# A change to a kernel

A Trainium2 kernel in Tile. Each change is traced through the code before it is run; then its result is given, and at the end why.

## The inputs

From the reference program:

~~~python
D_MODEL = 1024
BATCH = 1
SEQ = 256
DEPTH = 1
PLE_DIM = 256
LRU_WIDTH = D_MODEL
LRU_BLOCKS = 8
LRU_BLOCK = LRU_WIDTH // LRU_BLOCKS
CONV_WIDTH = 4
LRU_C = 8.0
LRU_A_MIN = 0.9
LRU_A_MAX = 0.999
GLA_HEADS = 4
GLA_DK = D_MODEL // 2 // GLA_HEADS
GLA_DV = D_MODEL // GLA_HEADS
GLA_RANK = 16
GLA_TAU = 16.0
GLA_CHUNK = 64
N_EXPERTS = 32
TOP_K = 4
D_FF = D_MODEL
SWIGLU_LIMIT = 7.0
SWIGLU_ALPHA = 1.702
MOE_BLOCK = 128
LN_EPS = 1e-5
RMS_EPS = 1e-5
DEEPNORM_ALPHA = (2.0 * DEPTH) ** 0.25
DEEPNORM_BETA = (8.0 * DEPTH) ** -0.25
IN_WIDTHS = [LRU_WIDTH, LRU_WIDTH, GLA_HEADS * GLA_DK, GLA_HEADS * GLA_DK,
             GLA_HEADS * GLA_DV, GLA_HEADS * GLA_DV, GLA_RANK, D_MODEL, D_MODEL]
IN_TOTAL = int(sum(IN_WIDTHS))
IN_SPLITS = [int(s) for s in np.cumsum(IN_WIDTHS)[:-1]]
kernel_name = "hybrid_rglru_gla_moe_deepnorm_ple"
_first_inputs = setup_inputs
~~~

The reference program's inputs, by name, type and shape:

~~~text
x: float32 [1, 256, 1024]
p: float32 [1, 1, 256, 256]
w_in: float32 [1, 1024, 7184]
conv_w: float32 [1, 4, 1024]
conv_b: float32 [1, 1024]
lru_w_r: float32 [1, 8, 128, 128]
lru_b_r: float32 [1, 1024]
lru_w_i: float32 [1, 8, 128, 128]
lru_b_i: float32 [1, 1024]
lru_lambda: float32 [1, 1024]
gla_w_gate: float32 [1, 16, 512]
gla_b_gate: float32 [1, 512]
gla_norm_g: float32 [1, 256]
w_out: float32 [1, 1024, 1024]
ln1_g: float32 [1, 1024]
ln1_b: float32 [1, 1024]
w_router: float32 [1, 1024, 32]
b_router: float32 [1, 32]
w_up: float32 [1, 32, 1024, 2048]
b_up: float32 [1, 32, 2048]
w_down: float32 [1, 32, 1024, 1024]
b_down: float32 [1, 32, 1024]
ln2_g: float32 [1, 1024]
ln2_b: float32 [1, 1024]
w_ple: float32 [1, 256, 1024]
w_ple_gate: float32 [1, 1024, 1024]
b_ple_gate: float32 [1, 1024]
~~~

## The kernel

This version passes the check below.

~~~python
from contextlib import ExitStack
import concourse.bass as bass
import concourse.tile as tile
from concourse import mybir
from concourse._compat import with_exitstack
from concourse.masks import make_identity
F32 = mybir.dt.float32
F32R = mybir.dt.float32r
BF = mybir.dt.bfloat16
I32 = mybir.dt.int32
U32 = mybir.dt.uint32
AF = mybir.ActivationFunctionType
OP = mybir.AluOpType
PSUM = bass.MemoryType.PSUM
T, D, KD = 256, 1024, 8
H, NE, C = 4, 32, 64
ALPHA = 2.0 ** 0.25
EPS = 1e-5
LIM = 7.0
OFF = 16384.0
COLS = {"xa": 0, "ga": 1024, "q": 2048, "k": 2560, "v": 3072, "go": 4096, "ma": 5136, "mb": 6160}
class Slots:
    def __init__(self, pool, n):
        self.pool, self.free, self.keep, self.held = pool, list(range(n)), 0, {}
    def take(self, name, shape=(2048,), dtype=F32, kept=True):
        if kept:
            self.keep -= 1
        assert self.free, (name, self.keep, list(self.held))
        i = self.free.pop(0)
        self.held[name] = i
        t = self.pool.tile([128, 2048], dtype, name=name, tag=f"slot{i}", bufs=1)
        if len(shape) == 1:
            return t
        letters = "abcd"[:len(shape)]
        return t.rearrange(f"p ({' '.join(letters)}) -> p {' '.join(letters)}", **dict(zip(letters, shape)))
class Stream:
    def __init__(self, nc, slots):
        self.nc, self.slots, self.items, self.next, self.tiles = nc, slots, [], 0, {}
    def add(self, key, src, shape):
        self.items.append((key, src, shape))
    def pump(self, upto=1 << 30):
        while self.next < min(upto, len(self.items)) and len(self.slots.free) > self.slots.keep:
            key, src, shape = self.items[self.next]
            t = self.slots.take("_".join(map(str, key)), shape, kept=False)
            h = shape[0] // 2 if self.next == 0 else shape[0]
            for i in range(0, shape[0], h):
                self.nc.sync.dma_start(t[:, i:i + h], src[:, i:i + h])
            self.tiles[key] = t
            self.next += 1
    def get(self, key):
        return self.tiles[key]
    def done(self, key):
        del self.tiles[key]
        self.give("_".join(map(str, key)))
    def give(self, *names, keep=0):
        self.slots.keep += keep
        for name in names:
            self.slots.free.append(self.slots.held.pop(name))
        self.pump()
@with_exitstack
def hybrid_layer(ctx, tc, x, p, w_in, conv_w, conv_b, lru_w_r, lru_b_r, lru_w_i, lru_b_i, lru_lambda,
                 gla_w_gate, gla_b_gate, gla_norm_g, w_out, ln1_g, ln1_b, w_router, b_router,
                 w_up, b_up, w_down, b_down, ln2_g, ln2_b, w_ple, w_ple_gate, b_ple_gate, out, dbg=None):
    nc = tc.nc
    V, A, G, PE, SP = nc.vector, nc.scalar, nc.gpsimd, nc.tensor, nc.sync
    NS, PLE = 22, 28
    cp = ctx.enter_context(tc.tile_pool(name="cp", bufs=1))
    slots = Slots(ctx.enter_context(tc.tile_pool(name="slots", bufs=1)), NS)
    ps = ctx.enter_context(tc.tile_pool(name="ps", bufs=1, space=PSUM))
    ctx.enter_context(tc.manual_schedule())
    def dump(name, ap):
        if dbg is not None and name in dbg:
            SP.dma_start(dbg[name], ap)
    def pt(tag, shape, name):
        return ps.tile(shape, F32, name=name, tag=tag, bufs={"a": 4, "b": 2, "c": 2}[tag])
    st = Stream(nc, slots)
    take, give = slots.take, st.give
    PIECES = [(n, i) for n, m in (("xa", 4), ("q", 2), ("k", 2), ("v", 4), ("ga", 4), ("ma", 4), ("go", 4)) for i in range(m)]
    PIECES += [("mb", 0), ("mb", 1), ("wo", 0), ("mb", 2), ("wo", 1), ("mb", 3), ("wo", 2), ("wo", 3)]
    w_in_v = w_in[0].rearrange("(k p) c -> p k c", p=128)
    w_out_v = w_out[0].rearrange("(k p) c -> p k c", p=128)
    for n, i in PIECES:
        if n == "wo":
            st.add((n, i), w_out_v[:, 2 * i:2 * i + 2, :], (2, 1024))
        else:
            c0 = COLS[n] + 256 * i
            st.add((n, i), w_in_v[:, :, c0:c0 + 256], (8, 256))
    order = []
    for e in range(NE + 1):
        ups = [] if e == NE else [(("up", e, k), w_up[0, e].rearrange("(k p) c -> p k c", p=128)[:, k:k + 1, :], (1, 2048)) for k in range(KD)]
        dns = [] if e == 0 else [(("dn", e - 1, q), w_down[0, e - 1].rearrange("(q p j) c -> p q j c", p=128, j=2)[:, q, :, :], (2, 1024)) for q in range(4)]
        order += ups[:3] + dns + ups[3:]
        if e == PLE - 1:
            order.append((("ple", 0), w_ple[0].rearrange("(k p) c -> p k c", p=128), (2, 1024)))
    wpg = w_ple_gate[0].rearrange("(k p) c -> p k c", p=128)
    for i in range(4):
        order.append((("pg", i), wpg[:, 2 * i:2 * i + 2, :], (2, 1024)))
    for item in order:
        st.add(*item)
    X = cp.tile([128, 2, D], F32, name="X")
    ident = cp.tile([128, 128], F32, name="ident")
    parT = cp.tile([128, 128], F32, name="parT")
    parTB = cp.tile([128, 128], F32, name="parTB")
    wrt = cp.tile([128, KD, NE], F32, name="wrt")
    bub = cp.tile([128, 2048], BF, name="bub")
    bd = cp.tile([128, D], F32, name="bd")
    iota64 = cp.tile([128, 2, C], F32, name="iota64")
    iota32 = cp.tile([128, NE], F32, name="iota32")
    tri = cp.tile([128, 128], F32, name="tri")
    ones = cp.tile([128, 128], F32, name="ones")
    epsc = cp.tile([128, 1], F32, name="epsc")
    fold = cp.tile([128, NE], F32, name="fold")
    foldb = cp.tile([128, NE], BF, name="foldb")
    csb = cp.tile([128, 2, NE], F32, name="csb")
    xh = take("xh", (KD, T), F32R, kept=False)
    xl = take("xl", (KD, T), F32R, kept=False)
    gw = take("gw", (2, 8, 128), kept=False)
    wr, wi = gw[:, 0], gw[:, 1]
    slots.keep = 6 + 8
    c1 = ctx.enter_context(ExitStack())
    p1 = c1.enter_context(tc.tile_pool(name="p1", bufs=1, side="right"))
    c3 = c1.enter_context(ExitStack())
    p3 = c3.enter_context(tc.tile_pool(name="p3", bufs=1, side="right"))
    par = p3.tile([128, 128], F32, name="par")
    parB = p3.tile([128, 128], F32, name="parB")
    wglr = p3.tile([128, KD, 16], F32, name="wglr")
    wglh = p3.tile([128, KD, 16], F32R, name="wglh")
    wgll = p3.tile([128, KD, 16], F32R, name="wgll")
    wgt = bd[0:16, 0:512]
    mk = p3.tile([128, 6, C], I32, name="mk")
    eye64 = p3.tile([128, C], F32, name="eye64")
    ii = p3.tile([128, C], I32, name="ii")
    jj = p3.tile([128, C], I32, name="jj")
    gt = p3.tile([128, C], I32, name="gt")
    for t in range(2):
        SP.dma_start(X[:, t, :], x[0, t * 128:(t + 1) * 128, :])
    V.memset(par, 0.0)
    V.memset(parB, 0.0)
    V.memset(ones, 1.0)
    V.memset(epsc, EPS)
    make_identity(nc, ident)
    G.iota(ii, pattern=[[1, C]], base=0, channel_multiplier=0)
    G.iota(jj, pattern=[[0, C]], base=0, channel_multiplier=1)
    ROWS = {}
    r0 = 0
    early = ("cw", "cb", "br", "bi", "lam", "bg")
    for name, src, n in (("cw", conv_w[0].rearrange("k (b c) -> (k b) c", c=128), 32),
                         ("cb", conv_b.rearrange("o (b c) -> (o b) c", c=128), 8),
                         ("br", lru_b_r.rearrange("o (b c) -> (o b) c", c=128), 8),
                         ("bi", lru_b_i.rearrange("o (b c) -> (o b) c", c=128), 8),
                         ("lam", lru_lambda.rearrange("o (b c) -> (o b) c", c=128), 8),
                         ("bg", gla_b_gate.rearrange("o (b c) -> (o b) c", c=128), 4),
                         ("ng", gla_norm_g.rearrange("o (b c) -> (o b) c", c=128), 2),
                         ("g1", ln1_g.rearrange("o (b c) -> (o b) c", c=128), 8),
                         ("b1", ln1_b.rearrange("o (b c) -> (o b) c", c=128), 8),
                         ("g2", ln2_g.rearrange("o (b c) -> (o b) c", c=128), 8),
                         ("b2", ln2_b.rearrange("o (b c) -> (o b) c", c=128), 8)):
        ROWS[name] = r0
        r0 += n
        if name in early:
            A.dma_start(par[r0 - n:r0, :], src)
        else:
            if name == "ng":
                r0 = ROWS[name] = 0
                r0 = n
            G.dma_start(parB[r0 - n:r0, :], src)
    st.pump(2)
    SP.dma_start(wr, lru_w_r[0].rearrange("b c d -> c b d"))
    SP.dma_start(wi, lru_w_i[0].rearrange("b c d -> c b d"))
    st.pump(3)
    SP.dma_start(wglr, w_in_v[:, :, 5120:5136])
    SP.dma_start(wgt, gla_w_gate[0])
    st.pump()
    G.memset(tri, 1.0)
    G.affine_select(out=tri, in_=tri, compare_op=OP.is_gt, fill=0.0, base=0, pattern=[[1, 128]], channel_multiplier=-1)
    G.iota(iota64, pattern=[[0, 2], [1, C]], base=-int(OFF), channel_multiplier=0, allow_small_or_imprecise_dtypes=True)
    G.iota(iota32, pattern=[[1, NE]], base=0, channel_multiplier=0, allow_small_or_imprecise_dtypes=True)
    V.tensor_scalar(jj, jj, 63, None, op0=OP.bitwise_and)
    V.tensor_tensor(gt, ii, jj, op=OP.is_gt)
    V.tensor_tensor(eye64, ii, jj, op=OP.is_equal)
    V.tensor_tensor(ii, ii, jj, op=OP.bitwise_xor)
    for lv in range(6):
        V.tensor_scalar(jj, ii, lv, None, op0=OP.logical_shift_right)
        V.scalar_tensor_tensor(mk[:, lv, :], jj, 1, gt, op0=OP.is_equal, op1=OP.mult)
    V.tensor_tensor(fold, ident[:, 0:32], ident[:, 32:64], op=OP.add)
    V.tensor_tensor(fold, fold, ident[:, 64:96], op=OP.add)
    V.tensor_tensor(fold, fold, ident[:, 96:128], op=OP.add)
    V.tensor_copy(foldb, fold)
    yb = vv = FF = None
    def take_yb():
        nonlocal yb
        yb = take("yb", (8, T))
    def take_vv():
        nonlocal vv
        vv = take("vv", (2, D))
    def take_FF():
        nonlocal FF
        FF = take("FF", (H, 4, 128))
        G.memset(FF, 0.0)
    def hold(n):
        slots.keep += n
    def pc(name, i):
        return (parT if name in early else parTB)[:, ROWS[name] + i:ROWS[name] + i + 1]
    W3 = {}
    def split(n):
        if n >= len(PIECES):
            return
        key = PIECES[n]
        w = st.get(key)
        f = w.rearrange("p a b -> p (a b)")
        hi, lo = take(f"whi{n}", dtype=F32R), take(f"wlo{n}", dtype=F32R)
        W3[key] = [t.rearrange("p (a b) -> p a b", a=w.shape[1]) for t in (hi, lo)]
        for s in (slice(0, 1024), slice(1024, 2048)):
            A.activation(hi[:, s], f[:, s], AF.Copy)
            V.tensor_tensor(lo[:, s], f[:, s], hi.bitcast(F32)[:, s], op=OP.subtract)
        st.done(key)
    def split_done(key):
        n = PIECES.index(key)
        give(f"whi{n}", f"wlo{n}", keep=2 if n + 3 < len(PIECES) else 0)
    def w3(key, fn):
        return fn(W3[key][0]), fn(W3[key][1])
    def mm3(o, l, r, ks, first=True, last=True):
        n = [(k, i, j) for i, j in ((0, 0), (0, 1), (1, 0)) for k in ks]
        for m, (k, i, j) in enumerate(n):
            PE.matmul(o, lhsT=l(k)[i], rhs=r(k)[j], start=first and m == 0, stop=last and m == len(n) - 1)
    def xs(k):
        return xh[:, k, :], xl[:, k, :]
    for k2 in range(4):
        px = pt("a", [128, 2, T], "px")
        for t in range(2):
            for k in range(2):
                kk = 2 * k2 + k
                PE.transpose(px[:, k, t * 128:(t + 1) * 128], X[:, t, kk * 128:(kk + 1) * 128], ident)
        sl = slice(2 * k2, 2 * k2 + 2)
        A.activation(xh[:, sl, :], px, AF.Copy)
        V.tensor_tensor(xl[:, sl, :], px, xh.bitcast(F32)[:, sl, :], op=OP.subtract)
    split(0)
    pp = pt("b", [128, 128], "pp")
    PE.transpose(pp, par, ident)
    V.tensor_copy(parT, pp)
    split(1)
    rr, ix, aa, ya = (take(n, (8, T)) for n in ("rr", "ix", "aa", "ya"))
    gk = take("gk", (2, 4, T))
    gc = take("gc", (2, 4, T))
    gq = take("gq", (2, 4, T))
    gd = take("gd", (2, 4, T))
    qT, kT, bc = gk[:, 0], gk[:, 1], gc[:, 0]
    S = gc[:, 1, 0:2].rearrange("p a (b i) -> p (a b) i", i=C)
    zb, ez = gq[:, 0], gd[:, 0]
    lamc = p3.tile([128, 8], F32, name="lamc")
    nlam = p3.tile([128, 8], F32, name="nlam")
    lu = p3.tile([128, 8], F32, name="lu")
    lw = p3.tile([128, 8], F32, name="lw")
    lw2 = p3.tile([128, 8], F32, name="lw2")
    gT = bd[0:16, 512:768]
    lam = parT[:, ROWS["lam"]:ROWS["lam"] + 8]
    def lru_decay():
        V.scalar_tensor_tensor(lu, lam, -1.0, lam, op0=OP.mult, op1=OP.min)
        A.activation(lu, lu, AF.Exp)
        G.tensor_scalar(lw, lu, 2.0, None, op0=OP.add)
    def lru_decay2():
        V.reciprocal(lw, lw)
        G.tensor_tensor(lw, lw, lu, op=OP.mult)
        G.tensor_tensor(lw2, lw, lw, op=OP.mult)
        G.tensor_scalar(lamc, lw2, 1.0 / 19.0, None, op0=OP.mult)
        for m in (17, 15, 13, 11, 9, 7, 5, 3):
            G.tensor_scalar(lamc, lamc, 1.0 / m, None, op0=OP.add)
            G.tensor_tensor(lamc, lamc, lw2, op=OP.mult)
        G.tensor_scalar(lamc, lamc, 1.0, None, op0=OP.add)
        G.tensor_tensor(lamc, lamc, lw, op=OP.mult)
        G.tensor_scalar(nlam, lam, -8.0, 0.0, op0=OP.mult, op1=OP.max)
        G.tensor_scalar(lamc, lamc, 16.0, None, op0=OP.mult)
        G.tensor_tensor(lamc, lamc, nlam, op=OP.add)
        G.tensor_scalar(nlam, lamc, -1.0, None, op0=OP.mult)
    def glr_split():
        A.activation(wglh, wglr, AF.Copy)
        V.tensor_tensor(wgll, wglr, wglh.bitcast(F32), op=OP.subtract)
    def par_late():
        pp = pt("b", [128, 128], "pp")
        PE.transpose(pp, parB, ident)
        V.tensor_copy(parTB, pp)
    def glr():
        pg = pt("b", [128, T], "pg")
        mm3(pg[:16, :], lambda k: (wglh[:, k, :], wgll[:, k, :]), xs, range(KD))
        V.tensor_copy(gT, pg[:16, :])
    def decay1():
        for h2 in range(2):
            pz = pt("b", [128, 2, T], "pz")
            for h in (2 * h2, 2 * h2 + 1):
                PE.matmul(pz[:, h % 2, :], lhsT=wgt[:, h * 128:(h + 1) * 128], rhs=gT, start=True, stop=True)
            for h in (2 * h2, 2 * h2 + 1):
                V.tensor_scalar(zb[:, h, :], pz[:, h % 2, :], pc("bg", h), None, op0=OP.add)
        V.scalar_tensor_tensor(ez, zb, -1.0, zb, op0=OP.mult, op1=OP.min)
    def decay2():
        A.activation(ez, ez, AF.Exp)
    def decay3():
        A.activation(ez, ez, AF.Ln, bias=1.0)
    def decay4():
        V.scalar_tensor_tensor(zb, zb, 0.0, ez, op0=OP.min, op1=OP.subtract)
        for h in range(H):
            V.tensor_tensor_scan(bc[:, h, :], ones[:, 0:1].to_broadcast([128, T]), zb[:, h, :], 0.0, op0=OP.mult, op1=OP.add)
    def clear_bd():
        G.memset(bd, 0.0)
    def late_loads():
        A.dma_start(wrt, w_router[0].rearrange("(k p) e -> p k e", p=128))
        lru["brt"] = p1.tile([1, NE], F32, name="brt")
        A.dma_start(lru["brt"], b_router)
        A.dma_start(bd[:32], b_down[0])
        A.dma_start(bd[32:33], ln1_b)
        A.dma_start(bd[64:65], ln1_g)
        A.dma_start(bd[65:66], ln2_g)
        A.dma_start(bd[66:67], ln2_b)
        A.dma_start(bd[67:68], b_ple_gate)
    xc, QK, lru = {}, {}, {}
    def proj(n, b):
        o = pt("b" if n == "mb" else "a", [128, T], "pj")
        key, c = (n, b // 2), b % 2
        i = PIECES.index(key)
        if c == 0:
            split(i + 2)
        mm3(o, lambda k: w3(key, lambda w: w[:, k, c * 128:(c + 1) * 128]), xs, range(KD))
        if c:
            split_done(key)
        return o
    def conv(b, o):
        t = xc[b] = aa[:, b]
        V.tensor_scalar(t, o, pc("cw", 24 + b), pc("cb", b), op0=OP.mult, op1=OP.add)
        for s in (1, 2, 3):
            V.scalar_tensor_tensor(t[:, s:], o[:, :T - s], pc("cw", (3 - s) * 8 + b), t[:, s:], op0=OP.mult, op1=OP.add)
    def lru_gates(b):
        t = xc.pop(b)
        o = pt("b", [128, 2, T], "lg")
        PE.matmul(o[:, 0, :], lhsT=wr[:, b, :], rhs=t, start=True, stop=True)
        PE.matmul(o[:, 1, :], lhsT=wi[:, b, :], rhs=t, start=True, stop=True)
        A.activation(rr[:, b, :], o[:, 0, :], AF.Sigmoid, bias=pc("br", b))
        A.activation(ix[:, b, :], o[:, 1, :], AF.Sigmoid, bias=pc("bi", b))
        G.tensor_tensor(ix[:, b, :], ix[:, b, :], t, op=OP.mult)
    def lru_exp(bs):
        for b in bs:
            A.activation(aa[:, b, :], rr[:, b, :], AF.Exp, scale=nlam[:, b:b + 1])
    def lru_tanh(bs):
        for b in bs:
            A.activation(rr[:, b, :], rr[:, b, :], AF.Tanh, scale=lamc[:, b:b + 1])
    def lru_sq(h):
        A.activation(ya[:, h], aa[:, h], AF.Square)
    def lru_one(h):
        V.scalar_tensor_tensor(rr[:, h], ya[:, h], 1.0, rr[:, h], op0=OP.add, op1=OP.mult)
    def lru_sqrt(h):
        A.activation(rr[:, h], rr[:, h], AF.Sqrt)
    def lru_in(h):
        V.tensor_tensor(rr[:, h], rr[:, h], ix[:, h], op=OP.mult)
    def lru_scan(bs):
        for b in bs:
            V.tensor_tensor_scan(ya[:, b, :], aa[:, b, :], rr[:, b, :], 0.0, op0=OP.mult, op1=OP.add)
    def half(t, r, s):
        if len(t.shape) == 3:
            t = t.rearrange("p h t -> p (h t)")
        return t.rearrange("p (m r s) -> p m r s", r=2, s=s)[:, :, r, :]
    def lvl_prep(lv):
        s = 1 << lv
        d, k2 = gd[:, lv % 2], gq[:, lv % 2]
        QK[lv] = k2
        ref = half(bc, 0, s)[:, :, s - 1:s].to_broadcast([128, H * T // (2 * s), s])
        G.tensor_tensor(half(d, 0, s), ref, half(bc, 0, s), op=OP.subtract)
        V.tensor_tensor(half(d, 1, s), half(bc, 1, s), ref, op=OP.subtract)
        A.activation(d, d, AF.Exp, scale=1.0 / 16.0)
        G.tensor_tensor(half(k2, 0, s), half(d, 0, s), half(kT, 0, s), op=OP.mult)
        V.tensor_tensor(half(k2, 1, s), half(d, 1, s), half(qT, 1, s), op=OP.mult)
    def gram(l, r):
        o = pt("c", [128, 8, C], "gr")
        for h in range(H):
            for c in range(4):
                PE.matmul(o[64 * (c % 2):64 * (c % 2) + 64, 2 * h + c // 2, :], lhsT=l[:, h, c * C:(c + 1) * C],
                          rhs=r[:, h, c * C:(c + 1) * C], start=True, stop=True)
        return o
    def diag():
        o = gram(kT, qT)
        V.tensor_tensor(S, o, eye64[:, None, :].to_broadcast([128, 8, C]), op=OP.mult)
    def lvl(lv):
        k2 = QK.pop(lv)
        if lv < 6:
            o = gram(k2, k2)
            V.copy_predicated(S, mk[:, lv:lv + 1, :].to_broadcast([128, 8, C]), o)
        elif lv == 6:
            o = pt("c", [128, H, 2, C], "gr6")
            for h in range(H):
                for t in range(2):
                    PE.matmul(o[:64, h, t, :], lhsT=k2[:, h, t * 128:t * 128 + 64], rhs=k2[:, h, t * 128 + 64:t * 128 + 128],
                              start=True, stop=True)
            V.tensor_copy(FF[:64, :, 0:4:3, 64:128], o[:64])
        else:
            o = pt("c", [128, H, 128], "gr7")
            for h in range(H):
                PE.matmul(o[:, h, :], lhsT=k2[:, h, 0:128], rhs=k2[:, h, 128:256], start=True, stop=True)
            A.activation(FF[:, :, 1, :], o, AF.Copy)
    def assemble():
        sv = S.rearrange("p (h t) i -> p h t i", t=2)
        V.tensor_copy(FF[:64, :, 0:4:3, 0:64], sv[:64])
        V.tensor_copy(FF[64:, :, 0:4:3, 64:128], sv[64:])
    def gla_pools():
        c3.close()
        lru["p4"] = c1.enter_context(tc.tile_pool(name="p4", bufs=1, side="right"))
    def load_bu():
        bu = lru["bu"] = take("bu")
        G.memset(bu, 0.0)
    def load_bu2():
        bu = lru["bu"]
        for i in (0, 2, 3):
            A.dma_start(bu[32 * i:32 * i + 32], b_up[0])
    def split_bu(n):
        bu = lru["bu"]
        i, m = divmod(n, 3)
        if m == 0:
            A.activation(bub[(0, 64, 96)[i]:], bu[(0, 64, 96)[i]:], AF.Copy)
        else:
            r, c = slice((64, 96)[i], 128), slice((m - 1) * 1024, m * 1024)
            V.tensor_tensor(bu[r, c], bu[r, c], bub[r, c], op=OP.subtract)
    def router_prep():
        wrb = lru["p4"].tile([128, KD, NE], F32, name="wrb")
        ws = lru["ws"] = lru["p4"].tile([128, 2, NE], F32, name="ws")
        g1, b1 = (parTB[:, ROWS[n]:ROWS[n] + 8, None].to_broadcast([128, KD, NE]) for n in ("g1", "b1"))
        G.tensor_tensor(wrb, wrt, b1, op=OP.mult)
        G.tensor_tensor(wrt, wrt, g1, op=OP.mult)
        for i, w in enumerate((wrt, wrb)):
            V.tensor_reduce(ws[:, i, :], w.rearrange("p k e -> p e k"), axis=mybir.AxisListType.X, op=OP.add)
    def router_prep2():
        o = pt("c", [128, 2, NE], "cs")
        PE.matmul(o[:, 0, :], lhsT=ones, rhs=lru["ws"][:, 0, :], start=True, stop=True)
        PE.matmul(o[:, 1, :], lhsT=ones, rhs=lru["ws"][:, 1, :], start=True, stop=False)
        PE.matmul(o[:, 1, :], lhsT=ones[0:1, :], rhs=lru["brt"], start=False, stop=True)
        V.tensor_copy(csb, o)
    sqs = {}
    def gla_out(h):
        sqs[h] = lru["p4"].tile([128, 2, T], F32, name="sq", tag="sq", bufs=2)
        o = pt("c", [128, 2, T], "go")
        for b in range(2):
            for t in range(2):
                PE.matmul(o[:, b, :], lhsT=vv[:, t, h * 256 + b * 128:h * 256 + b * 128 + 128],
                          rhs=FF[:, h, 2 * t:2 * t + 2, :], start=(t == 0), stop=(t == 1))
        V.tensor_copy(yb[:, 2 * h:2 * h + 2, :], o)
        G.tensor_tensor(sqs[h], yb[:, 2 * h:2 * h + 2, :], yb[:, 2 * h:2 * h + 2, :], op=OP.mult)
    def gla_ms(h):
        if h == 0:
            lru["ms"] = lru["p4"].tile([128, H, 2], F32, name="ms")
        o = pt("c", [128, 2], "ms")
        for t in range(2):
            for b in range(2):
                PE.matmul(o[:, t:t + 1], lhsT=sqs[h][:, b, t * 128:(t + 1) * 128], rhs=ones[:, 0:1], start=(b == 0), stop=(b == 1))
        V.tensor_scalar(lru["ms"][:, h, :], o, 1.0 / 256.0, EPS, op0=OP.mult, op1=OP.add)
    def gla_sqrt():
        A.activation(lru["ms"], lru["ms"], AF.Sqrt)
        V.reciprocal(lru["ms"], lru["ms"])
    def gla_norm(h):
        o = pt("c", [128, T], "ri")
        for t in range(2):
            PE.matmul(o[:, t * 128:(t + 1) * 128], lhsT=lru["ms"][:, h, t:t + 1].to_broadcast([128, 128]), rhs=ident, start=True, stop=True)
        for b in range(2):
            V.scalar_tensor_tensor(yb[:, 2 * h + b, :], yb[:, 2 * h + b, :], pc("ng", b), o, op0=OP.mult, op1=OP.mult)
    def tmp(n, pool, bufs):
        return pool.tile([128, T], F32, name=n, tag="tmp", bufs=bufs)
    def ev_q(b, o):
        V.tensor_scalar(qT[:, b, :], o, 128.0 ** -0.5, None, op0=OP.mult)
    def ev_k(b, o):
        V.tensor_copy(kT[:, b, :], o)
    def ev_ga(b, o):
        gl = tmp("gl", p1, 3)
        A.activation(gl, o, AF.Gelu_apprx_tanh)
        G.tensor_tensor(ya[:, b, :], ya[:, b, :], gl, op=OP.mult)
    def ev_go(b, o):
        sg = tmp("sg", p1, 3)
        A.activation(sg, o, AF.Sigmoid)
        V.tensor_tensor(sg, sg, o, op=OP.mult)
        G.tensor_tensor(yb[:, b, :], yb[:, b, :], sg, op=OP.mult)
    def ev_ma(b, o):
        sg = tmp("sg", p1, 3)
        A.activation(sg, o, AF.Sigmoid)
        G.tensor_tensor(ya[:, b, :], ya[:, b, :], sg, op=OP.mult)
    def ev_mb(b, o):
        sg = lru["p4"].tile([128, T], F32, name="sga", tag="sga", bufs=2)
        A.activation(sg, o, AF.Sigmoid)
        V.tensor_tensor(sg, sg, yb[:, b, :], op=OP.mult)
        V.tensor_tensor(yb[:, b, :], ya[:, b, :], sg, op=OP.add)
        yhl = lru["yhl"]
        A.activation(yhl[:, b % 4, 0], yb[:, b, :], AF.Copy)
        V.tensor_tensor(yhl[:, b % 4, 1], yb[:, b, :], yhl.bitcast(F32)[:, b % 4, 0], op=OP.subtract)
    def vblock(n):
        i, t = divmod(n, 2)
        if t == 0:
            split(PIECES.index(("v", i)) + 2)
        o = pt("a", [128, 256], "pv")
        mm3(o, lambda k: [a[:, t * 128:(t + 1) * 128] for a in xs(k)], lambda k: w3(("v", i), lambda w: w[:, k, :]), range(KD))
        if t:
            split_done(("v", i))
        A.activation(vv[:, t, i * 256:(i + 1) * 256], o, AF.Copy)
    hooks = {}
    def at(i, fn, *args):
        hooks.setdefault(i, []).append((fn, args))
    seq = []
    for n, m in (("xa", 8), ("q", 4), ("k", 4), ("v", 8), ("ga", 8), ("ma", 8), ("go", 8)):
        seq += [(n, b) for b in range(m)]
    h0, h1 = slice(0, 4), slice(4, 8)
    at(0, lru_decay)
    at(1, lru_decay2)
    at(1, glr_split)
    for b in range(8):
        at(b + 3, lru_gates, b)
    at(8, glr)
    at(9, decay1)
    at(9, par_late)
    at(10, give, "gw")
    at(10, hold, 1)
    at(11, lru_exp, range(0, 4))
    at(11, lru_tanh, range(0, 4))
    at(12, lru_exp, range(4, 8))
    at(12, lru_tanh, range(4, 8))
    at(12, decay2)
    at(12, lru_sq, h0)
    at(13, lru_sq, h1)
    at(13, lru_one, h0)
    at(14, decay3)
    at(14, lru_one, h1)
    at(15, take_vv)
    at(15, decay4)
    at(15, lru_sqrt, h0)
    at(16, lru_sqrt, h1)
    at(16, lru_in, h0)
    at(17, lru_in, h1)
    at(17, lru_scan, range(0, 4))
    at(18, lru_scan, range(4, 8))
    at(18, hold, 1)
    at(18, give, "rr", "ix", "aa")
    at(18, lvl_prep, 0)
    at(19, lvl_prep, 1)
    at(20, diag)
    for lv in range(8):
        i = 21 + 4 * lv // 3
        at(i, lvl, lv)
        if lv < 6:
            at(i, lvl_prep, lv + 2)
        if lv == 4:
            at(i, take_FF)
        if lv == 5:
            at(i, assemble)
            at(i, give, "gc", "gd", "gk")
    at(30, hold, 1)
    at(30, give, "gq")
    at(30, gla_pools)
    at(31, take_yb)
    at(11, clear_bd)
    at(14, late_loads)
    for h in range(4):
        at(31 + h, gla_out, h)
        at(33 + h, gla_ms, h)
        at(38 + h, gla_norm, h)
    at(34, hold, 1)
    at(34, give, "vv", "FF")
    at(34, load_bu)
    at(36, load_bu2)
    at(37, gla_sqrt)
    for n in range(7):
        at(39 + n, split_bu, n)
    at(44, router_prep)
    at(46, router_prep2)
    EV = {"xa": conv, "q": ev_q, "k": ev_k, "ga": ev_ga, "ma": ev_ma, "go": ev_go}
    for i, (n, b) in enumerate(seq):
        if n == "v":
            vblock(b)
        else:
            EV[n](b, proj(n, b))
        for fn, args in hooks.pop(i, []):
            fn(*args)
    assert not hooks, hooks
    dump("ya", ya)
    dump("yb", yb)
    slots.keep += 1
    give("bu")
    lru["yhl"] = take("yhl", (4, 2, T), F32R)
    acc = {}
    def y_out(j):
        key = ("wo", j // 2)
        if j % 2 == 0:
            split(PIECES.index(key) + 2)
        for t in range(2):
            for hf in range(2):
                if j == 0:
                    acc[t, hf] = pt("a", [128, 512], "acc")
                mm3(acc[t, hf], lambda j: [lru["yhl"][:, j % 4, i, t * 128:(t + 1) * 128] for i in range(2)],
                    lambda j: w3(key, lambda w: w[:, j % 2, hf * 512:(hf + 1) * 512]), (j,), j == 0, j == 7)
        if j % 2:
            split_done(key)
    warm = lru["p4"].tile([128, 1], F32, name="warm")
    for b in range(0, 10, 2):
        for i in range(2):
            if b < 8:
                ev_mb(b + i, proj("mb", b + i))
        if b == 6:
            A.activation(warm, epsc, AF.Sqrt)
            give("xh", "xl", keep=1)
            nT = take("nT", (KD, T))
            give("ya", "yb")
        for i in range(2):
            if b >= 2:
                y_out(b - 2 + i)
    give("yhl")
    c1.close()
    mw = ctx.enter_context(tc.tile_pool(name="mw", bufs=1, side="right"))
    def stats(src, sb, t, hf):
        V.bn_stats(sb[:, t, hf, :], src[:, t, hf * 512:(hf + 1) * 512])
    def ln_scale(sb, name):
        mv = mw.tile([128, 2, 2], F32, name=name + "m", tag="lnm")
        sc = mw.tile([128, 2, 2], F32, name=name + "c", tag="lnc")
        for t in range(2):
            V.bn_aggr(mv[:, t, :], sb[:, t, :, :])
        A.activation(sc[:, :, 0], mv[:, :, 1], AF.Sqrt, bias=epsc)
        V.reciprocal(sc[:, :, 0], sc[:, :, 0])
        V.scalar_tensor_tensor(sc[:, :, 1], mv[:, :, 0], -1.0, sc[:, :, 0], op0=OP.mult, op1=OP.mult)
        return sc
    sb1 = mw.tile([128, 2, 2, 6], F32, name="sb1")
    for t in range(2):
        for hf in range(2):
            xr = X[:, t, hf * 512:(hf + 1) * 512]
            V.scalar_tensor_tensor(xr, xr, ALPHA, acc[t, hf], op0=OP.mult, op1=OP.add)
            o = pt("c", [128, 4, 128], "tn")
            for k in range(4):
                PE.transpose(o[:, k, :], X[:, t, (4 * hf + k) * 128:(4 * hf + k + 1) * 128], ident)
            A.activation(nT[:, 4 * hf:4 * hf + 4, t * 128:(t + 1) * 128], o, AF.Copy)
    for t in range(2):
        for hf in range(2):
            stats(X, sb1, t, hf)
    lgp = mw.tile([128, T], F32, name="lgp", tag="k1")
    o = pt("b", [128, T], "lgp")
    for k in range(KD):
        j = k % 4
        PE.matmul(o[32 * j:32 * j + 32, :], lhsT=wrt[:, k, :], rhs=nT[:, k, :], start=(k < 4), stop=(k >= 4), tile_position=(0, 32 * j))
    give("nT")
    A.activation(lgp, o, AF.Copy)
    sc1 = ln_scale(sb1, "l1")
    lgs = mw.tile([128, 2, NE], F32, name="lgs")
    lgo = pt("b", [128, 2, NE], "lgt")
    for t in range(2):
        PE.matmul(lgo[:, t, :], lhsT=lgp[:, t * 128:(t + 1) * 128], rhs=fold, start=True, stop=True)
    for t in range(2):
        V.scalar_tensor_tensor(lgs[:, t, :], csb[:, 0, :], sc1[:, t, 1:2], csb[:, 1, :], op0=OP.mult, op1=OP.add)
    for t in range(2):
        V.scalar_tensor_tensor(lgs[:, t, :], lgo[:, t, :], sc1[:, t, 0:1], lgs[:, t, :], op0=OP.mult, op1=OP.add)
    dump("logits", lgs)
    A.activation(X[:, 0, :], X[:, 0, :], AF.Identity, scale=sc1[:, 0, 0:1], bias=sc1[:, 0, 1:2])
    G.tensor_scalar(X[:, 1, :], X[:, 1, :], sc1[:, 1, 0:1], sc1[:, 1, 1:2], op0=OP.mult, op1=OP.add)
    dump("n1", X)
    m8 = mw.tile([128, 2, 8], F32, name="m8")
    i8 = mw.tile([128, 2, 8], U32, name="i8")
    nm = mw.tile([128, 2, 1], F32, name="nm")
    eq = mw.tile([128, 2, NE, 4], F32, name="eq", tag="sgt")
    mask = mw.tile([128, 2, NE], F32, name="mask")
    gate = mw.tile([128, 2, NE], F32, name="gate")
    gs = mw.tile([128, 2], F32, name="gs")
    posb = mw.tile([128, 2, NE], F32, name="posb")
    for t in range(2):
        V.max(m8[:, t, :], lgs[:, t, :])
    for t in range(2):
        V.max_index(i8[:, t, :], m8[:, t, :], lgs[:, t, :])
    for t in range(2):
        V.tensor_tensor(eq[:, t], iota32[:, :, None].to_broadcast([128, NE, 4]), i8[:, t:t + 1, 0:4].to_broadcast([128, NE, 4]), op=OP.is_equal)
    V.tensor_reduce(mask, eq, axis=mybir.AxisListType.X, op=OP.add)
    rk = pt("b", [128, 3, NE], "rk")
    PE.matmul(rk[:, 0, :], lhsT=tri, rhs=mask[:, 0, :], start=True, stop=True)
    PE.matmul(rk[:, 1, :], lhsT=ones, rhs=mask[:, 0, :], start=True, stop=False)
    PE.matmul(rk[:, 1, :], lhsT=tri, rhs=mask[:, 1, :], start=False, stop=True)
    V.tensor_scalar(nm, m8[:, :, 0:1], -1.0, None, op0=OP.mult)
    for t in range(2):
        A.activation(gate[:, t, :], lgs[:, t, :], AF.Exp, bias=nm[:, t, :])
    V.scalar_tensor_tensor(posb, mask, -OFF, rk[:, 0:2, :], op0=OP.mult, op1=OP.add)
    dump("posb", posb)
    cnt = mw.tile([128, NE], F32, name="cnt")
    def gates():
        o = pt("b", [128, NE], "cn")
        PE.matmul(o, lhsT=ones, rhs=mask[:, 0, :], start=True, stop=False)
        PE.matmul(o, lhsT=ones, rhs=mask[:, 1, :], start=False, stop=True)
        V.tensor_copy(cnt, o)
        for t in range(2):
            V.scalar_tensor_tensor(gate[:, t, :], gate[:, t, :], 1.0, mask[:, t, :], op0=OP.mult, op1=OP.mult, accum_out=gs[:, t:t + 1])
        V.reciprocal(gs, gs)
        for t in range(2):
            V.tensor_scalar(gate[:, t, :], gate[:, t, :], gs[:, t:t + 1], None, op0=OP.mult)
        dump("gate", gate)
    XE = {}
    xe0 = mw.tile([128, KD, C], F32, name="xe0")
    def gather_start(g):
        oh = mw.tile([128, 2, 4, C], F32, name="oh", tag="oh")
        for i in ((0,), (1, 2, 3)) if g == 0 else ((0, 1, 2, 3),):
            e, n = 4 * g + i[0], len(i)
            for t in range(2):
                V.tensor_tensor(oh[:, t, i[0]:i[0] + n], iota64[:, 0:1, :].to_broadcast([128, n, C]),
                                posb[:, t, e:e + n, None].to_broadcast([128, n, C]), op=OP.is_equal)
        if g:
            gather_take(g)
        return oh
    def gather_take(g):
        XE[g] = take(f"xe{g}", (KD, T))
    def gather_mm(oh, xe, k2, i0=0, i1=4):
        c0 = xe.shape[2] - (i1 - i0) * C
        for k in (2 * k2, 2 * k2 + 1):
            o = pt("c", [128, 256], "ga")[:, :(i1 - i0) * C]
            for t in range(2):
                PE.matmul(o, lhsT=X[:, t, k * 128:(k + 1) * 128], rhs=oh[:, t, i0:i1], start=(t == 0), stop=(t == 1))
            d = xe[:, k, c0:]
            if k % 2:
                A.activation(d, o, AF.Identity, scale=pc("g1", k), bias=pc("b1", k))
            else:
                V.tensor_scalar(d, o, pc("g1", k), pc("b1", k), op0=OP.mult, op1=OP.add)
    def up_start(sel):
        gu = [pt("a", [128, 512], "gu0"), pt("a", [128, 512], "gu1")]
        for a in range(2):
            for hf in range(2):
                PE.matmul(gu[a][64 * hf:64 * hf + 64, :], lhsT=sel, rhs=bub[:, a * 1024 + hf * 512:a * 1024 + hf * 512 + 512],
                          start=True, stop=False, tile_position=(0, 64 * hf))
        return gu
    def up_mm(gu, xk, w, last, parts=(0, 1)):
        for a in parts:
            for hf in range(2):
                PE.matmul(gu[a][64 * hf:64 * hf + 64, :], lhsT=xk, rhs=w[:, (a - parts[0]) * 1024 + hf * 512:(a - parts[0]) * 1024 + hf * 512 + 512],
                          start=False, stop=last, tile_position=(0, 64 * hf))
    mo = None
    def swiglu(gu):
        gc, uc, sg = mo[:, 0], mo[:, 1], mo[:, 2]
        V.tensor_scalar(gc, gu[0], LIM, None, op0=OP.min)
        A.activation(sg, gc, AF.Sigmoid, scale=1.702)
        V.tensor_scalar(uc, gu[1], LIM, -LIM, op0=OP.min, op1=OP.max)
        V.scalar_tensor_tensor(uc, uc, 1.0, gc, op0=OP.add, op1=OP.mult)
        V.tensor_tensor(uc, uc, sg, op=OP.mult)
        return uc
    def act_T(act):
        aT = mo[:, 3].rearrange("p (q i) -> p q i", q=4)
        o = pt("b", [128, 4, 128], "aTp")
        for q in range(4):
            c, j = divmod(q, 2)
            PE.transpose(o[:, q, :], act[:, c * 256 + j:(c + 1) * 256:2], ident)
        A.activation(aT, o, AF.Copy)
        return aT
    def down_mm(o, aT, q, w, js=(0, 1)):
        hf, c = divmod(q, 2)
        for j in js:
            for dh in range(2):
                PE.matmul(o[64 * dh:64 * dh + 64, :], lhsT=aT[:, 2 * c + j, hf * 64:hf * 64 + 64],
                          rhs=w[:, j - js[0], dh * 512:(dh + 1) * 512], start=(q == 0 and j == 0), stop=(q == 3 and j == 1),
                          tile_position=(0, 64 * dh))
    def y_evac(o, y, par):
        for dh in range(2):
            src, dst = o[64 * dh:64 * dh + 64, :], y[64 * par:64 * par + 64, dh * 512:(dh + 1) * 512]
            if dh:
                V.tensor_copy(dst, src)
            else:
                A.activation(dst, src, AF.Copy)
    def scatter_mat(cols, n):
        sg = mw.tile([128, 2, 2, C], F32, name="sgt", tag="sgt")
        for t in range(2):
            for i in range(n):
                pos, gt = cols(i, t)
                V.tensor_scalar(sg[:, t, i, :], iota64[:, 0, :], pos, gt, op0=OP.is_equal, op1=OP.mult)
        se = mw.tile([128, T], F32, name="se", tag="se", bufs=2)
        o = pt("b", [128, T], "sp")
        for t in range(2):
            PE.transpose(o[:64 * n, t * 128:(t + 1) * 128], sg[:, t, 0:n, :], ident)
        A.activation(se[:64 * n], o[:64 * n], AF.Copy)
        return se
    z = None
    def scatter(y, se, t, n, first=False):
        for dh in range(2):
            o = pt("c", [128, 512], "sc")
            PE.matmul(o, lhsT=se[:64 * n, t * 128:(t + 1) * 128], rhs=y[:64 * n, dh * 512:(dh + 1) * 512], start=True, stop=True)
            if first:
                V.tensor_copy(z[:, t, dh * 512:(dh + 1) * 512], o)
                continue
            V.tensor_tensor(z[:, t, dh * 512:(dh + 1) * 512], z[:, t, dh * 512:(dh + 1) * 512], o, op=OP.add)
    def bc_row(r, dh):
        o = pt("c", [128, 512], "bc")
        PE.matmul(o, lhsT=ident[64:68, 64 + r:65 + r].to_broadcast([4, 128]), rhs=bd[64:68, dh * 512:(dh + 1) * 512], start=True, stop=True)
        return o
    def z_init():
        gtT = mw.tile([33, T], F32, name="gtT", tag="k1")
        V.memset(gtT, ALPHA)
        o = pt("b", [32, T], "gtp")
        for t in range(2):
            PE.transpose(o[:, t * 128:(t + 1) * 128], gate[:, t, :], ident)
        V.tensor_copy(gtT[:32, :], o)
        for dh in range(2):
            sl = slice(dh * 512, (dh + 1) * 512)
            for t in range(2):
                o = pt("c", [128, 512], "zb")
                PE.matmul(o, lhsT=gtT[:, t * 128:(t + 1) * 128], rhs=bd[:33, sl], start=True, stop=True)
                V.tensor_tensor(z[:, t, sl], z[:, t, sl], o, op=OP.add)
            o = bc_row(0, dh)
            for t in range(2):
                w = mo[:, 0]
                V.scalar_tensor_tensor(w, X[:, t, sl], ALPHA, o, op0=OP.mult, op1=OP.mult)
                V.tensor_tensor(z[:, t, sl], z[:, t, sl], w, op=OP.add)
    late = {}
    def late_take():
        late["pp"] = take("pp", (2, 4, T))
        late["ple"], late["gb2"] = take("ple", (2, D)), take("gb2", (2, D))
        G.dma_start(late["pp"][:, 0, 0:2], p[0, 0].rearrange("(t p) c -> p t c", p=128))
    def ple_mm():
        ple, gb2, pt2, pTt = late["ple"], late["gb2"], late["pp"][:, 0, 0:2], late["pp"][:, 1, 0:2]
        o = pt("b", [128, 2, T], "ppT")
        for kk in range(2):
            for t in range(2):
                PE.transpose(o[:, kk, t * 128:(t + 1) * 128], pt2[:, t, kk * 128:(kk + 1) * 128], ident)
        V.tensor_copy(pTt, o)
        w = st.get(("ple", 0))
        for t in range(2):
            for dh in range(2):
                o = pt("c", [128, 512], "pl")
                for kk in range(2):
                    PE.matmul(o, lhsT=pTt[:, kk, t * 128:(t + 1) * 128], rhs=w[:, kk, dh * 512:(dh + 1) * 512], start=(kk == 0), stop=(kk == 1))
                A.activation(ple[:, t, dh * 512:(dh + 1) * 512], o, AF.Copy)
        st.done(("ple", 0))
        for r in range(2):
            for dh in range(2):
                A.activation(gb2[:, r, dh * 512:(dh + 1) * 512], bc_row(1 + r, dh), AF.Copy)
    EX, PAIR = {}, {}
    y2 = None
    def up_slot(e, k):
        g, i = divmod(e, 4)
        if k == 0:
            EX[e] = {"gu": up_start(foldb[:, e:e + 1].to_broadcast([128, 64]))}
        up_mm(EX[e]["gu"], XE[g][:, k, i * C:(i + 1) * C] if e else xe0[:, k, :], st.get(("up", e, k))[:, 0, :], k == KD - 1)
        st.done(("up", e, k))
        if k == KD - 1:
            EX[e]["act"] = swiglu(EX[e]["gu"])
    def mid(e):
        EX[e]["aT"] = act_T(EX[e]["act"])
        if e % 2 == 0:
            PAIR[e // 2] = (y2[:, e // 2 % 2],
                            scatter_mat(lambda i, t: (posb[:, t, e + i:e + i + 1], gate[:, t, e + i:e + i + 1]), 2))
    def down(e):
        o = pt("b", [128, 512], "dn")
        for q in range(4):
            down_mm(o, EX[e]["aT"], q, st.get(("dn", e, q)))
            st.done(("dn", e, q))
        y_evac(o, PAIR[e // 2][0], e % 2)
        del EX[e]
    def overflow():
        ov = take("ov", (2, 1024))
        xb = mw.tile([128, NE], F32, name="xb")
        cum = mw.tile([128, NE], F32, name="cum")
        sta = mw.tile([128, NE], F32, name="sta")
        sel = mw.tile([128, NE], F32, name="sel")
        tmo = mw.tile([128, NE], F32, name="tmo")
        ctr = mw.tile([128, 1], F32, name="ctr")
        sc = mw.tile([128, 8], F32, name="osc")
        ti = mw.tile([1, 2], I32, name="ti")
        V.tensor_scalar(xb, cnt, 64.0, None, op0=OP.is_gt)
        for c in (128.0, 192.0):
            V.scalar_tensor_tensor(xb, cnt, c, xb, op0=OP.is_gt, op1=OP.add)
        V.tensor_tensor_scan(cum, ones[:, 0:NE], xb, 0.0, op0=OP.mult, op1=OP.add)
        V.tensor_tensor(sta, cum, xb, op=OP.subtract)
        V.memset(ctr, -1.0)
        V.tensor_copy(ti[:, 0:1], cum[0:1, NE - 1:NE])
        n = nc.values_load(ti[0:1, 0:1], min_val=0, max_val=15)
        def dot(a, o):
            V.scalar_tensor_tensor(tmo, a, 1.0, sel, op0=OP.mult, op1=OP.mult, accum_out=o)
        with tc.If(n > 0):
            with tc.For_i(0, n, 1):
                V.tensor_scalar(ctr, ctr, 1.0, None, op0=OP.add)
                V.tensor_scalar(sel, sta, ctr, None, op0=OP.is_le)
                V.scalar_tensor_tensor(sel, cum, ctr, sel, op0=OP.is_gt, op1=OP.mult)
                dot(iota32, sc[:, 0:1])
                V.tensor_copy(ti[:, 1:2], sc[0:1, 0:1])
                er = nc.values_load(ti[0:1, 1:2], min_val=0, max_val=NE - 1, engines=[mybir.EngineType.SP])
                dot(sta, sc[:, 1:2])
                V.tensor_tensor(sc[:, 1:2], ctr, sc[:, 1:2], op=OP.subtract)
                V.tensor_scalar(sc[:, 1:2], sc[:, 1:2], 64.0, 64.0, op0=OP.mult, op1=OP.add)
                for t in range(2):
                    dot(posb[:, t, :], sc[:, 2 + t:3 + t])
                    V.tensor_tensor(sc[:, 2 + t:3 + t], sc[:, 2 + t:3 + t], sc[:, 1:2], op=OP.subtract)
                    dot(gate[:, t, :], sc[:, 4 + t:5 + t])
                dot(fold, sc[:, 6:7])
                selb = mw.tile([128, C], BF, name="selb")
                V.tensor_copy(selb, sc[:, 6:7].to_broadcast([128, C]))
                oh = mw.tile([128, 2, C], F32, name="oho")
                for t in range(2):
                    V.tensor_scalar(oh[:, t], iota64[:, 0, :], sc[:, 2 + t:3 + t], None, op0=OP.is_equal)
                xo = ov[:, 1, 0:512].rearrange("p (k c) -> p k c", k=KD)
                for k2 in range(4):
                    gather_mm(oh[:, :, None, :], xo, k2, 0, 1)
                gu = up_start(selb)
                def wload(src):
                    w = ov[:, 0]
                    SP.dma_start(w, src)
                    return w
                for k in range(KD):
                    for a in range(2):
                        w = wload(w_up[0, bass.ds(er, 1), k * 128:(k + 1) * 128, a * 1024:(a + 1) * 1024].rearrange("o p c -> p (o c)"))
                        up_mm(gu, xo[:, k, :], w, k == KD - 1, (a,))
                aT = act_T(swiglu(gu))
                y = y2[:, 1]
                se = scatter_mat(lambda i, t: (sc[:, 2 + t:3 + t], sc[:, 4 + t:5 + t]), 1)
                o = pt("b", [128, 512], "dn")
                dnv = w_down[0].rearrange("e (q p j) c -> e q j p c", p=128, j=2)
                for q in range(4):
                    for j in range(2):
                        w = wload(dnv[bass.ds(er, 1), q, j].rearrange("o p c -> p (o c)"))
                        down_mm(o, aT, q, w.rearrange("p (j c) -> p j c", j=1), (j,))
                y_evac(o, y, 0)
                for t in range(2):
                    scatter(y, se, t, 1)
        give("ov")
    def gate_split(i):
        w = st.get(("pg", i))
        hi, lo = take(f"pgh{i}", (2, D), F32R), take(f"pgl{i}", (2, D), F32R)
        WG[i] = hi, lo
        for j in range(2):
            A.activation(hi[:, j], w[:, j], AF.Copy)
        return lambda en: [en.tensor_tensor(lo[:, j], w[:, j], hi.bitcast(F32)[:, j], op=OP.subtract) for j in range(2)]
    sb2 = mw.tile([128, 2, 2, 6], F32, name="sb2")
    mv2 = mw.tile([128, 2, 2], F32, name="mv2")
    WG = {}
    def norm2(t):
        for hf in range(2):
            stats(z, sb2, t, hf)
        V.bn_aggr(mv2[:, t, :], sb2[:, t, :, :])
        A.activation(mv2[:, t, 1:2], mv2[:, t, 1:2], AF.Sqrt, bias=epsc)
        for hf in range(2):
            sl = slice(hf * 512, (hf + 1) * 512)
            V.scalar_tensor_tensor(z[:, t, sl], z[:, t, sl], mv2[:, t, 0:1], late["gb2"][:, 0, sl], op0=OP.subtract, op1=OP.mult)
        V.reciprocal(mv2[:, t, 1:2], mv2[:, t, 1:2])
        for hf in range(2):
            sl = slice(hf * 512, (hf + 1) * 512)
            V.scalar_tensor_tensor(z[:, t, sl], z[:, t, sl], mv2[:, t, 1:2], late["gb2"][:, 1, sl], op0=OP.mult, op1=OP.add)
    def trans2(t):
        for hf in range(2):
            o = pt("b", [128, 4, 128], "t2")
            for k in range(4):
                PE.transpose(o[:, k, :], z[:, t, (4 * hf + k) * 128:(4 * hf + k + 1) * 128], ident)
            d = [h[:, 4 * hf:4 * hf + 4, t * 128:(t + 1) * 128] for h in h2]
            A.activation(d[0], o, AF.Copy)
            V.tensor_tensor(d[1], o, h2[0].bitcast(F32)[:, 4 * hf:4 * hf + 4, t * 128:(t + 1) * 128], op=OP.subtract)
    def gate_start(tag, *chunks):
        for t, c0, c1 in chunks:
            o = pgs[t, c0, c1] = pt(tag, [128, c1 - c0], "pg")
            PE.matmul(o, lhsT=ident[64:68, 67:68].to_broadcast([4, 128]), rhs=bd[64:68, c0:c1], start=True, stop=False)
    def gate_mm(i, j, *chunks):
        for k in range(KD):
            for t, c0, c1 in chunks:
                PE.matmul(pgs[t, c0, c1], lhsT=h2[i][:, k, t * 128:(t + 1) * 128], rhs=WG[k // 2][j][:, k % 2, c0:c1],
                          start=False, stop=((i, j) == (0, 1) and k == KD - 1))
    def finish(n, t, c0, c1):
        sg = mo[:, n, :c1 - c0]
        A.activation(sg, pgs[t, c0, c1], AF.Sigmoid)
        V.tensor_tensor(sg, sg, late["ple"][:, t, c0:c1], op=OP.mult)
        V.tensor_tensor(z[:, t, c0:c1], z[:, t, c0:c1], sg, op=OP.add)
        SP.dma_start(out[0, t * 128:(t + 1) * 128, c0:c1], z[:, t, c0:c1])
    oh = gather_start(0)
    for k2 in range(4):
        gather_mm(oh, xe0, k2, 0, 1)
    for e in range(NE):
        g = e // 4
        for k in range(KD):
            if k == 0:
                hold(3 * (e == 0) + (e in (2, 13)) + (e % 4 == 2 and e < NE - 4) + 3 * (e == PLE - 2))
                if e == 1:
                    y2 = take("y2", (2, D))
                if e == 3:
                    z = take("z", (2, D))
                if e == 8:
                    z_init()
                if e == PLE - 1:
                    late_take()
                if e == PLE:
                    ple_mm()
            if e == 0 and k == KD - 1:
                mo = take("mo", (4, 512))
            up_slot(e, k)
            if e == 0 and k == 1:
                gates()
            if e and k == 1:
                mid(e - 1)
            if e and k == 2:
                down(e - 1)
                if e == 14:
                    overflow()
            if e > 2 and e % 2 and k in (4, 5):
                scatter(*PAIR[e // 2 - 1], k - 4, 2, e == 3)
            if e == 0 and k == KD - 1:
                gather_take(0)
                for k2 in range(4):
                    gather_mm(oh, XE[0], k2, 1, 4)
            if e % 4 == 3 and e < NE - 1:
                if k == 0:
                    oh = gather_start(g + 1)
                if k % 2:
                    gather_mm(oh, XE[g + 1], k // 2)
            if e % 4 == 3 and k == KD - 1:
                give(f"xe{g}")
    slots.keep = 0
    pgs = {}
    c0, c1 = ((0, 0, 512), (0, 512, 1024)), ((1, 0, 512), (1, 512, 768), (1, 768, 1024))
    gate_start("a", *c0, *c1[:2])
    mid(NE - 1)
    warm = mw.tile([128, 1], F32, name="warm2")
    A.activation(warm, epsc, AF.Sqrt)
    down(NE - 1)
    h2 = [take(n, (KD, T), F32R) for n in ("h2h", "h2l")]
    scatter(*PAIR[NE // 2 - 1], 0, 2)
    gate_split(0)(G)
    norm2(0)
    lo1 = gate_split(1)
    scatter(*PAIR[NE // 2 - 1], 1, 2)
    trans2(0)
    lo1(V)
    gate_split(2)(G)
    gate_split(3)(G)
    dump("z", z)
    norm2(1)
    gate_mm(0, 0, *c0)
    gate_mm(1, 0, *c0)
    trans2(1)
    gate_mm(0, 1, *c0)
    gate_start("c", c1[2])
    for n, c in enumerate(c0):
        finish(n, *c)
    for n, c in enumerate(c1):
        for i, j in ((0, 0), (1, 0), (0, 1)):
            gate_mm(i, j, c)
        finish((2 + n) % 4, *c)
_INS = ['x', 'p', 'w_in', 'conv_w', 'conv_b', 'lru_w_r', 'lru_b_r', 'lru_w_i', 'lru_b_i', 'lru_lambda',
        'gla_w_gate', 'gla_b_gate', 'gla_norm_g', 'w_out', 'ln1_g', 'ln1_b', 'w_router', 'b_router',
        'w_up', 'b_up', 'w_down', 'b_down', 'ln2_g', 'ln2_b', 'w_ple', 'w_ple_gate', 'b_ple_gate']
_OUTS = [((1, 256, 1024), 'float32')]
def kernel(**inputs):
    import numpy as _np
    import concourse.bacc as _bacc
    import concourse.tile as _tile
    from concourse import mybir as _mybir
    from concourse.bass_utils import run_bass_kernel_spmd as _run
    nc = _bacc.Bacc("TRN2", target_bir_lowering=False, num_devices=1)
    arrays, args = {}, []
    for name in _INS:
        a = _np.ascontiguousarray(inputs[name])
        arrays[f"in_{name}_dram"] = a
        args.append(nc.dram_tensor(f"in_{name}_dram", a.shape, _mybir.dt.from_np(a.dtype), kind="ExternalInput").ap())
    for i, (shape, dtype) in enumerate(_OUTS):
        dt = _mybir.dt.from_np(_np.dtype(dtype))
        args.append(nc.dram_tensor(f"out_{i}_dram", shape, dt, kind="ExternalOutput").ap())
    with _tile.TileContext(nc) as tc:
        hybrid_layer(tc, *args)
    r = _run(nc, [arrays], core_ids=[0])
    got = tuple(r.results[0][f"out_{i}_dram"] for i in range(len(_OUTS)))
    return got[0]
~~~

## The check

Each version is built for the chip and then run in the instruction-level simulator with its race detector on. The run must end, and the outputs must be finite and agree with the reference within bounds. A version can fail by a data race, a semaphore race, a deadlock, NaN or inf, wrong values, a read of memory that it has not written, or a refusal by the build. The simulator fills memory that was never written with NaN and refuses most reads of bytes that still belong to an earlier tile. Tile gives a tile its slot at its first write; tiles of one tag take their slots in the order in which the code first writes them, while other ready work may be reordered; a deadlock over slots is found when the kernel is built. The race detector takes semaphore waits and drains, with what follows from them, as order. Queue order serves between TensorE's matmuls and transposes, except in the row-tile case below; on another engine it does not order a compute instruction's write after an earlier compute instruction's read, whatever the distance. It also counts as data races, when nothing orders them, two engines on one PSUM bank and 32-partition quadrant, reads included; two matmuls from different row tiles of one tiling mode into one bank and quadrant; and two Pool instructions in which different Q7 cores both read or both write the same 16 partitions, the cores being counted from each operand's start partition. A wait on an engine's compute instruction covers its earlier compute instructions. Most reads of SBUF or PSUM bytes last written under another tensor's name are refused, padding included.

## Change 1, to the kernel above

~~~diff
--- before.py
+++ after.py
@@ -698,12 +698,12 @@
     def gather_take(g):
         XE[g] = take(f"xe{g}", (KD, T))
     def gather_mm(oh, xe, k2, i0=0, i1=4):
-        c0 = xe.shape[2] - (i1 - i0) * C
+        c0 = min(i0 * C, xe.shape[2] - C)
         for k in (2 * k2, 2 * k2 + 1):
             o = pt("c", [128, 256], "ga")[:, :(i1 - i0) * C]
             for t in range(2):
                 PE.matmul(o, lhsT=X[:, t, k * 128:(k + 1) * 128], rhs=oh[:, t, i0:i1], start=(t == 0), stop=(t == 1))
-            d = xe[:, k, c0:]
+            d = xe[:, k, c0:c0 + (i1 - i0) * C]
             if k % 2:
                 A.activation(d, o, AF.Identity, scale=pc("g1", k), bias=pc("b1", k))
             else:
@@ -893,7 +893,7 @@
                         w = wload(w_up[0, bass.ds(er, 1), k * 128:(k + 1) * 128, a * 1024:(a + 1) * 1024].rearrange("o p c -> p (o c)"))
                         up_mm(gu, xo[:, k, :], w, k == KD - 1, (a,))
                 aT = act_T(swiglu(gu))
-                y = y2[:, 1]
+                y = y2[:, 0]
                 se = scatter_mat(lambda i, t: (sc[:, 2 + t:3 + t], sc[:, 4 + t:5 + t]), 1)
                 o = pt("b", [128, 512], "dn")
                 dnv = w_down[0].rearrange("e (q p j) c -> e q j p c", p=128, j=2)
@@ -957,7 +957,7 @@
         g = e // 4
         for k in range(KD):
             if k == 0:
-                hold(3 * (e == 0) + (e in (2, 13)) + (e % 4 == 2 and e < NE - 4) + 3 * (e == PLE - 2))
+                hold(3 * (e == 0) + (e in (2, NE - 2)) + (e % 4 == 2 and e < NE - 4) + 3 * (e == PLE - 2))
                 if e == 1:
                     y2 = take("y2", (2, D))
                 if e == 3:
@@ -977,14 +977,17 @@
                 mid(e - 1)
             if e and k == 2:
                 down(e - 1)
-                if e == 14:
-                    overflow()
-            if e > 2 and e % 2 and k in (4, 5):
-                scatter(*PAIR[e // 2 - 1], k - 4, 2, e == 3)
+            if e > 2 and e % 2 and k in (3, 4):
+                scatter(*PAIR[e // 2 - 1], k - 3, 2, e == 3)
+            if e == NE - 1 and k == 4:
+                assert st.next == len(st.items)
+                overflow()
             if e == 0 and k == KD - 1:
                 gather_take(0)
+            i = {(0, 7): 1, (1, 3): 2, (1, 7): 3}.get((e, k))
+            if i:
                 for k2 in range(4):
-                    gather_mm(oh, XE[0], k2, 1, 4)
+                    gather_mm(oh, XE[0], k2, i, i + 1)
             if e % 4 == 3 and e < NE - 1:
                 if k == 0:
                     oh = gather_start(g + 1)
~~~

### Trace

**Step 1. The hunks.**
1. `gather_mm`: the column start becomes `min(i0 * C, xe.shape[2] - C)` and the end becomes explicit. It touches `xe0`, `XE[g]`, `xo` and PSUM tag "c".
2. `overflow`: `y` moves from `y2[:, 1]` to `y2[:, 0]`.
3. `hold`: the extra reservation moves from `e == 13` to `e == NE - 2`.
4. Main loop: pair scatters move from k 4, 5 to k 3, 4. `overflow()` moves from e=14, k=2 to e=31, k=4, behind an assert on the stream.
5. Main loop: the gather for experts 1 to 3 is cut into three at (0,7), (1,3) and (1,7).

**Step 2. Column arithmetic in `gather_mm`.**
- `xe0` has shape (8, 64). With i0=0, i1=1, c0 = min(0, 0) = 0 and the slice is 0:64.
- `XE[0]` is 256 wide. i0=1, 2, 3 give c0 = 64, 128, 192, each 64 wide.
- The default call 0..4 gives c0 = min(0, 192) = 0 and 0:256.
- `xo` is 64 wide in `overflow`, giving 0:64.

The matmul takes `oh[:, t, i:i+1]`, [128,1,64], into 64 columns of one bank. That is the same form the `xe0` call already had, so the operands are legal.

**Step 3. Does every expert find its columns written?**
`up_slot(e, k)` reads `XE[g][:, k, i*C:(i+1)*C]`.
- Expert 1 starts at (1,0); its columns are gathered for all eight k at (0,7), after `gather_take(0)`.
- Expert 2 starts at (2,0); its columns come at (1,3).
- Expert 3 starts at (3,0); its columns come at (1,7).

Columns 0:64 of `XE[0]` stay unwritten, and expert 0 reads `xe0` instead (`if e else xe0`). Nothing reads the gap.

The `oh` tile now lives until (1,7). Its tag has one buffer, and the next `gather_start` is at (3,0), later in program order. `gather_start(0)` wrote all four blocks (`(0,), (1, 2, 3)`).

The new local `i` could only hurt a closure with a free `i`. `gate_mm`, `mid`'s lambda and `proj` each bind their own, so none sees it.

**Step 4. Scatters one k earlier.**
At e=3, k=3, `PAIR[0]` is scattered with `first=True`. `z` is taken at (3,0), and `y2[:, 0]` was completed by `down(1)` at (2,2). At e=31 the pair is 31//2-1 = 14, whose second half came from `down(29)` at (30,2). No scatter precedes its data. `z_init` at e=8 still adds onto an initialised `z`.

**Step 5. Which half of `y2` is free at e=31?**
`mid` assigns `y2[:, e // 2 % 2]`. Pair 14 gets half 0 and pair 15 gets half 1. `down(30)` at (31,2) has filled partitions 0..63 of half 1, which the final scatter needs.

`overflow` uses half 0. Pair 14's last reads are the scatters at k=3 (t=0) and k=4 (t=1). The scatter line stands above the overflow block within k=4, so these reads precede the overwrite in the code, and Tile draws that WAR edge. The overflow scatter reads only `y[:64]`, written by `y_evac(o, y, 0)`. The move to half 0 is what the new place requires.

**Step 6. Other shared tiles at (31,4).**
- `mo`: `mid(30)` transposed into `mo[:, 3]` and `down(30)` read it at k=2. `swiglu` for expert 31 comes only at k=7.
- "se", two buffers: pair 14, pair 15, then overflow. Pair 14's slot is released by the scatter at k=4. Pair 15's survives until the end. No later `scatter_mat` exists, since `mid(31)` is odd.
- PSUM "a", four buffers: expert 31 holds two, and overflow takes the two used by expert 30, read at (30,7).
- `X`, `posb`, `gate`, `cnt`, `bub`, `fold` and `parTB` have no writer between their old and new use. `z` is still before `norm2`.

After the loop, expert 31 resumes its open accumulation in its own two banks. `first_mm` clears only its own bank's bits, as the Trainium skill states under PSUM, so overflow's `start=True` in other banks cannot disturb it.

**Step 7. Slot accounting.**
Start of the MoE: `keep` was 14. The 32 splits take 64, and `split_done` returns 2 for n below 29, so 58. Eight takes (`rr` to `gd`) bring 14-6-8 = 0. The later holds pair with `vv`, `FF`, `yb`, `bu`, `yhl` and `nT`.

MoE holds: 3 at e=0 (mo, xe0 group, y2); e=2 gives z and xe1; e=6..26 give xe2..xe7; e=26 adds three for `pp`, `ple`, `gb2`; e=30 gives ov. 30 % 4 is 2, but 30 < 28 is false, so there is no stray hold. All balance.

At (31,4) the held slots are xe7, y2, z, mo, pp, ple and gb2: 7 of 22. The stream may use 15-1 = 14.

**Step 8. Does the assert hold?**
Remaining undone items at (31,4): up 5..7 (3), dn 31 (4), pg (4), so 11. Since 11 is at most 14 and `done` pumps each time, all are issued. Four slots are free; `take("ov")` succeeds.

End: xe7 is given at (31,7). Held are 6 plus 4 pg, leaving 12 free. `h2` and the gate splits need 2+8 = 10.

**Step 9. Could the SP queue lock?**
The stream loads stand ahead of overflow's `wload` on SP. Each waits on a slot whose `done` was called earlier in the code than the load's issue, so no load waits on overflow or anything after it. The pg and dn 31 loads depend on readers up to expert 31's fifth matmul. At e=14 the old placement also had loads queued ahead. No cycle forms.

**Step 10. The tail.**
`gate_start("a", ...)` takes four "a" buffers after `swiglu` of 31 and after overflow's reads. Its row-64 matmuls enter banks previously written by full-row matmuls and evacuated by VectorE, so the waits on that evacuation order them. The `ov` slot may serve an `h2` or `pg` half, whose bytes are each written before they are read. `norm2` reads `z` after overflow's adds through Tile's edges.

**Step 11. Weighing.**
No step left a fault. The riskiest new access is overflow's write of `y2[:, 0]` at e=31. It is closed by `if e > 2 and e % 2 and k in (3, 4)` standing ahead of the call, with pair 15 on half 1. The remaining doubt is the dynamic loop beside more late tiles. The forecast is that the version passes.

Verdict before the run: it passes the check (chance of passing: 88 in 100).

### Result

The version passed the check.

## Why change 1 passed

A near version read memory that it had not written, or went out of bounds:

~~~text
RuntimeError: Attempt to read data for sbuf tensor xe0_2831 (id: 236) accessed memory that's potentially conflicting with
  - up_0_6_2295 (line 31, id: 181)
~~~

From that version to this one:

~~~diff
--- before.py
+++ after.py
@@ -985,7 +985,8 @@
             if e == 0 and k == KD - 1:
                 gather_take(0)
-            if (e, k) in ((0, 7), (1, 3), (1, 7)):
+            i = {(0, 7): 1, (1, 3): 2, (1, 7): 3}.get((e, k))
+            if i:
                 for k2 in range(4):
-                    gather_mm(oh, XE[0], k2, e + k // 7, e + k // 7 + 1)
+                    gather_mm(oh, XE[0], k2, i, i + 1)
             if e % 4 == 3 and e < NE - 1:
                 if k == 0:
~~~

The easiest place to break is the cover of `XE[0]`, whose columns 64:256 are now filled one 64-column block per trip. `up_slot` reads `XE[g][:, k, i*C:(i+1)*C]`, so experts 1, 2 and 3 need 64:128, 128:192 and 192:256. The line `i = {(0, 7): 1, (1, 3): 2, (1, 7): 3}.get((e, k))` names each block once, and `c0 = min(i0 * C, xe.shape[2] - C)` places it at 64, 128 or 192, each ahead of the reader at (1,0), (2,0) or (3,0). Columns 0:64 are never written or read, because expert 0 uses the separate tile `xe0`.

The near version used `e + k // 7`, which gives 1 at (0,7), 1 again at (1,3) and 2 at (1,7). Block 3 is never gathered, so expert 3's matmuls read 192:256 unwritten. The slot still carried the bytes of `up_0_6`, which is what the message names. Two tiles share the name xe0; the conflict with a stream tile points to the slot one, `XE[0]`. The message does not print the reader, so expert 3 is the likely one.

The rule is the check's: most reads of bytes last written under another tensor's name are refused, as this one was. On a chip such a read would likely take stale weights; not run.

The trace in hindsight. Step 3 decided it: it matched the three gathers to experts 1, 2 and 3 and found the unread gap at 0:64.

Step 9 is false in "depend on readers up to expert 31's fifth matmul". With 7 slots held and 1 reserved, 14 serve the stream. After up 31,2 there are 17 items left; the third `done` in `down(30)` brings that to 14, so the last load is issued at (31,2), on a slot freed no later than that. The conclusion, no cycle, is unaffected.

The counts in steps 7 and 8 recompute: 58 returned, 11 items, 4 free slots. The 14 that step 7 places at the start of the MoE is the value set before the first projection; `keep` is 0 when the MoE begins. The pass settles the doubt about the dynamic loop beside late tiles for the simulator and the run's inputs only; the loop body runs only if some expert has more than 64 tokens, and the result does not show whether it ran.

To carry over. When one gather into a shared tile is split over several loop trips, evaluate the block index at every trip and check that each block a later expert reads is written exactly once, before that expert's first read.
